# A change to a kernel

A Trainium2 kernel in Tile. Each change is traced through the code before it is run; then its result is given, and at the end why.

## The inputs

From the reference program:

~~~python
D_MODEL = 2048
BATCH = 1
SEQ = 256
DEPTH = 1
DEC_BATCH = 8
DEC_SEQ = 4
PAST_LEN = 2048
PAGE_SIZE = 128
HEAD_DIM = 64
D_RWKV = D_MODEL // 2
N_HEADS = D_RWKV // HEAD_DIM
RANK_W = 64
RANK_A = 64
RANK_G = 160
D_SHIFT = 3 * D_RWKV + RANK_W + RANK_A + RANK_G
D_POOL = D_MODEL // 2
POOL_WINDOWS = (2, 4, 8, 16)
N_POOL_GROUPS = len(POOL_WINDOWS)
POOL_GROUP = D_POOL // N_POOL_GROUPS
POOL_HIST = max(POOL_WINDOWS) - 1
D_IN = D_SHIFT + D_POOL + 2 * D_MODEL
D_FF = 5632
CONV_W = 3
NORM_EPS = 1e-6
GN_EPS = 64e-5
kernel_name = 'rwkv7_pool_gated_hybrid_step'
_first_inputs = setup_inputs
_narrow_inputs = setup_inputs
~~~

The reference program's inputs, by name, type and shape:

~~~text
x_prompt: float32 [1, 256, 2048]
x_sample: float32 [8, 4, 2048]
state_shift: float32 [1, 8, 1, 3360]
state_wkv: float32 [1, 8, 16, 64, 64]
state_pool: float32 [1, 8, 15, 1024]
state_conv: float32 [1, 8, 2, 5632]
norm_pre_mix: float32 [1, 2048]
w_in: float32 [1, 2048, 8480]
mu_shift: float32 [1, 3360]
w0: float32 [1, 1024]
w2: float32 [1, 64, 1024]
a0: float32 [1, 1024]
a2: float32 [1, 64, 1024]
g2: float32 [1, 160, 1024]
k_k: float32 [1, 1024]
k_a: float32 [1, 1024]
r_k: float32 [1, 16, 64]
lnx_w: float32 [1, 1024]
lnx_b: float32 [1, 1024]
w_branch_a: float32 [1, 1024, 2048]
pool_w: float32 [1, 4, 256, 256]
pool_scale: float32 [1, 1024]
w_branch_b: float32 [1, 1024, 2048]
w_out: float32 [1, 2048, 2048]
norm_post_mix: float32 [1, 2048]
norm_pre_ffn: float32 [1, 2048]
w_ffn_in: float32 [1, 2048, 11264]
conv_w: float32 [1, 3, 5632]
conv_b: float32 [1, 5632]
w_ffn_out: float32 [1, 5632, 2048]
norm_post_ffn: float32 [1, 2048]
~~~

## The kernel

This version passes the check below. Parts that the changes do not touch are left out, as marked.

~~~python
import math
from contextlib import ExitStack
import numpy as np
import concourse.bass as bass
import concourse.tile as tile
from concourse import mybir
from concourse._compat import with_exitstack
F32 = mybir.dt.float32
F32R = mybir.dt.float32r
AF = mybir.ActivationFunctionType
ALU = mybir.AluOpType
AX = mybir.AxisListType
PSUM = bass.MemoryType.PSUM
DRAM = bass.MemoryType.DRAM
P = 128
D = 2048
KD = D // P
TP = 256
NB = 8
NS = 4
N = TP + NB * NS
DR = 1024
DP = 1024
DFF = 5632
NF = DFF // P
C = 64
NCH = TP // C
# ... lines 28 to 31 left out
HIST = 15
EPS = 1e-6
GN_EPS = 64e-5
DCY = -0.5 * math.exp(-0.5)
# ... lines 36 to 44 stand in the diff
    ("rkv", 1), ("pool", 1), ("rkv", 1), ("b", 16), ("rkv", 1), ("gate", 6), ("rkv", 1), ("gate", 10), ("ga", 15),
)
THIRDS = ((0, 16), (16, 16), (32, 12))
VEC = {}
_o = 0
for _n, _w in (
    ("g1", 16), ("mu", NZ), ("w0", 8), ("a0", 8), ("kk", 8), ("ka", 8), ("rk", 8), ("lw", 8), ("lb", 8),
    ("psc", 8), ("g2", 16), ("g3", 16), ("cw0", NF), ("cw1", NF), ("cw2", NF), ("cb", NF), ("g4", 16),
# ... lines 53 to 58 left out
for _n, _w in (
    ("ident", 128), ("ones", 128), ("bones", 128), ("gmask", 128), ("smask", 64), ("bmask", 8),
    ("scan", TP), ("inv0", 256), ("icnt", 16), ("eps", 1), ("gneps", 1), ("urow", 1),
# ... lines 62 to 73 left out
    same = (p[:, None] // 64 == p[None, :] // 64).astype(np.float32)
# ... lines 75 to 92 left out
def hybrid_step(ctx: ExitStack, tc: tile.TileContext, t):
    nc = tc.nc
    act, dve, pool, pe = nc.scalar, nc.vector, nc.gpsimd, nc.tensor
    cst = ctx.enter_context(tc.tile_pool(name="cst", bufs=1))
    wp = ctx.enter_context(tc.tile_pool(name="wp", bufs=3))
    xp = ctx.enter_context(tc.tile_pool(name="xp", bufs=1))
    psa = ctx.enter_context(tc.tile_pool(name="psa", bufs=3, space=PSUM))
    psb = ctx.enter_context(tc.tile_pool(name="psb", bufs=3, space=PSUM))
    psg = ctx.enter_context(tc.tile_pool(name="psg", bufs=2, space=PSUM))
# ... lines 102 to 109 left out
    def add_together(aps, nk=KD):
        us = [[] for _ in aps]
        for k0 in range(0, nk, 4):
            for a, u in zip(aps, us):
                u.append(len(units))
                units.append((a[:, k0:k0 + 4, :], 4))
        return us
    w_in = t["w_in"]
    seq_lo = add_together([w_in[24], w_in[25], t["w_g1"], w_in[26], w_in[27]])
    seq_pool, seq_pw, seq_rkv, seq_zgb, seq_bb, seq_zga = {}, {}, seq_lo[3:], [], [], []
    for kind, n in ORDER:
        for _ in range(n):
            if kind == "rkv":
                first = len(seq_rkv)
                seq_rkv += [add_units(w_in[26 + i], KD) for i in range(first, first + 6 - first % 6)]
            elif kind == "pool":
                for q, m in enumerate(PORDER):
                    seq_pool[m] = add_units(w_in[m], KD)
                    if q % 2 == 0 and q:
                        seq_pw[PORDER[q - 1] // 2] = add_units(t["pool_w"][:, 4 * (PORDER[q - 1] // 2):][:, :4], 4)
                seq_zga.append(add_units(w_in[50], KD))
                seq_pw[PORDER[-1] // 2] = add_units(t["pool_w"][:, 4 * (PORDER[-1] // 2):][:, :4], 4)
            elif kind == "b":
                seq_bb.append(add_units(t["w_branch_b"][len(seq_bb)], 8))
            elif kind == "gate":
                seq_zgb.append(add_units(w_in[8 + len(seq_zgb)], KD))
            else:
                seq_zga.append(add_units(w_in[50 + len(seq_zga)], KD))
    seq_ba = add_together([t["w_branch_a"][j] for j in range(BT)], 8)
    seq_ba += [add_units(t["w_branch_a"][j], 8) for j in range(BT, 16)]
    seq_out = [add_units(t["w_out"][j], KD) for j in range(16)]
    wf = t["w_ffn_in"]
    seq_ffn = []
# ... lines 143 to 155 stand in the diff
            if i in (4, 4 + 5, 4 + 10):
                x_load((i - 4) // 5 + 1)
            ap, nk = units[i]
            m = ap.shape[2]
            w = wp.tile([P, UK, P], F32, tag="raw", name="raw", bufs=7)
            if i:
                nc.sync.dma_start(out=w[:, :nk, :m], in_=ap)
            raw[i] = w
            cursor["load"] += 1
    def split_to(u):
        while cursor["split"] <= min(u, len(units) - 1):
            i = cursor["split"]
            load_to(i)
# ... lines 169 to 176 stand in the diff
            parts[i] = (hi, lo)
            cursor["split"] += 1
    later, lanes = [], []
    def defer(fn, slots=1):
        later.append([slots, fn])
# ... lines 182 to 184 left out
    class Lane:
        def __init__(self):
            self.todo, self.wait, self.until = [], 0, None
            lanes.append(self)
        def step(self):
# ... lines 190 to 207 left out
    def advance(half=False):
        if half:
            lane2.step()
            return
        for e in later:
            e[0] -= 1
        while later and later[0][0] <= 0:
            later.pop(0)[1]()
        for lane in lanes:
            lane.step()
    def drain_side():
        drain_later()
        while any(lane.todo for lane in lanes):
            for lane in lanes:
                lane.step()
    lane1, lane2, lane3 = Lane(), Lane(), Lane()
    def three(ps, hi, lo, xh, xl, start, stop):
        pe.matmul(ps, hi, xh, start=start, stop=False)
# ... lines 226 to 233 stand in the diff
        m, nk = units[u][0].shape[2], units[u][1]
        for j in range(nk):
            three(ps[:m, :N], hi[:, j, :m], lo[:, j, :m], xh[k + j], xl[k + j], k + j == 0, k + j == n - 1)
            if j % 4 == 3 or j == nk - 1:
                advance()
            elif j % 4 == 1:
                advance(True)
        return k + nk
    def dense(us, xh, xl):
        ps = psa.tile([P, 512], F32, tag="acc", name="acc")
        n = sum(units[u][1] for u in us)
        k = 0
        for u in us:
            k = dense_unit(ps, u, xh, xl, k, n)
        return ps
    def dense_together(uss, xh, xl, pools):
        pss = [p.tile([P, 512], F32, tag=tag, name="acc") for p, tag in pools]
# ... lines 251 to 256 stand in the diff
    xe = ExitStack()
    xr_p = xe.enter_context(tc.tile_pool(name="xr", bufs=1, side="right"))
    nc.scalar.dma_start(out=vec, in_=t["vec"])
# ... lines 260 to 264 left out
    def x_load(q):
        xq = xr_p.tile([P, 4, N], F32, name=f"xr{q}")
        xr.extend(xq[:, i] for i in range(4))
        if q == 0:
            load_to(0)
# ... lines 270 to 272 left out
            load_to(1)
# ... lines 274 to 277 left out
    load_to(15)
    def v_(name, i, n=1):
        return vec[:, VEC[name] + i:VEC[name] + i + n]
    def c_(name):
# ... lines 282 to 291 stand in the diff
    def exact_parts(h, l, src, held=False):
        i = act.copy(out=h, in_=src)
        if held:
            pin(i)
        dve.tensor_tensor(l, src, h.bitcast(F32), op=ALU.subtract)
    def rstd_of(sums, name, where):
        ps = psb.tile([P, 512], F32, tag="s", name="ps_rstd")
        for i, a in enumerate(sums):
            pe.matmul(ps[:, :N], ones, a, start=i == 0, stop=i == len(sums) - 1)
        r = where.tile([P, N], F32, tag=f"rstd_{name}", name=f"rstd_{name}")
        act.activation(out=r, in_=ps[:, :N], func=AF.Sqrt, scale=1.0 / D, bias=c_("eps"))
        dve.reciprocal(r, r)
        return r
    TC = N // 3
    def rstd_spread(sums, where, between=()):
        ps = psb.tile([P, 3, 2], F32, tag="s", name="ps_sum")
        for i, a in enumerate(sums):
            for c in range(3):
                pin(pe.matmul(ps[0:TC, c], a[:, c * TC:(c + 1) * TC], ones[:, 0:2],
                              start=i == 0 and c == 0, stop=i == len(sums) - 1 and c == 2))
            if i < len(between):
                between[i]()
        q = where.tile([TC, 3, 1], F32, tag="rq", name="rq")
        pin(act.activation(out=q, in_=ps[0:TC, :, 0:1], func=AF.Sqrt, scale=1.0 / D, bias=c_("eps")[0:TC]))
        pin(dve.reciprocal(q, q))
        dg = where.tile([TC, 3, TC], F32, tag="dg", name="dg")
        pin(dve.tensor_tensor(
            dg, ident[0:TC, 0:TC].unsqueeze(1).to_broadcast([TC, 3, TC]), q.to_broadcast([TC, 3, TC]), op=ALU.mult
        ))
        pr = psb.tile([P, 512], F32, tag="s", name="ps_spread")
        pin(pe.matmul(pr[:, :N], ones[0:TC], dg.rearrange("p c t -> p (c t)"), start=True, stop=True))
        return pr[:, :N]
    acc = cst.tile([P, N], F32, tag="acc1", name="acc1")
    xh, xl = [None] * KD, [None] * KD
    norms = {}
    def first_parts(k):
        xh[k], xl[k] = scaled_parts(k, xr[k], v_("g1", k))
    def first_squares(k):
# ... lines 330 to 332 left out
        sq = xr_p.tile([P, N], F32, tag="sq", name="sq", bufs=3)
        act.activation(out=sq, in_=xr[k], func=AF.Square)
        pool.tensor_tensor(acc, acc, sq, op=ALU.add)
# ... lines 336 to 355 left out
    pss = dense_together(seq_lo, xh, xl, [(psb, "s"), (psg, "g"), (psg, "g"), (psa, "acc"), (psa, "acc")])
# ... lines 357 to 368 left out
    def shift_mix(z, ps, m, out, then=None):
# ... lines 370 to 394 left out
    def then_g(z):
        act.activation(out=z, in_=z, func=AF.Tanh, scale=0.5)
        dve.tensor_scalar(z, z, 0.5, 0.5, op0=ALU.mult, op1=ALU.add)
# ... lines 398 to 400 left out
    def then_g1():
        then_g(zg1)
        act.copy(out=zg1_s, in_=zg1)
        dve.tensor_tensor(zg1_s[32:64], zg1[32:64], zg1_s[32:64].bitcast(F32), op=ALU.subtract)
    pool.memset(sh_out[:, 26, :], 0.0)
    shift_mix(24, pss[0], P, zwa, then_wa)
    shift_mix(25, pss[1], P, zg0, then_g0)
    drain_later()
    shift_mix(26, pss[2], 96, zg1, then_g1)
    xe.close()
    pe2, pe3 = ExitStack(), ExitStack()
    kp = pe2.enter_context(tc.tile_pool(name="kp", bufs=1, side="right"))
    G = 2
    W2 = [P, G, N]
    NC2 = NCH * G
    HALF = (slice(0, 64), slice(64, 128))
    VR = (slice(0, 32), slice(64, 96))
    UR = (slice(32, 64), slice(96, 128))
    def arow(par, blk):
        o = (64 if par == 0 else 0) + 32 * blk
# ... lines 421 to 426 stand in the diff
        kkr = kp.tile(W2, F32, tag="t2", name="kkr")
        sq = kp.tile(W2, F32, tag="t3", name="sq")
        for i in range(G):
            pin(act.activation(out=kkr[:, i], in_=kx[:, i], func=AF.Copy, scale=v_("kk", p0 + i)))
        act.activation(out=sq, in_=kkr, func=AF.Square)
# ... lines 432 to 437 left out
        for i in range(G):
            m = p0 + i
            for dst, h, row in ((thw, HALF[0], 0), (tha, HALF[1], 1)):
                ps = psb.tile([P, 512], F32, tag="s", name="ps_w")
# ... lines 442 to 463 stand in the diff
        cum = kp.tile(W2, F32, tag="t3", name="cum")
        for i in range(G):
            dve.tensor_tensor_scan(cum[:, i, :TP], c_("scan"), ld[:, i, :TP], 0.0, op0=ALU.mult, op1=ALU.add)
        pool.tensor_copy(cum[:, :, TP:TP + NB], ld[:, :, TP:TP + NB])
        for s in range(1, NS):
            o = TP + s * NB
            pool.tensor_tensor(cum[:, :, o:o + NB], cum[:, :, o - NB:o], ld[:, :, o:o + NB], op=ALU.add)
# ... lines 471 to 476 left out
        act.activation(out=eN, in_=cum, func=AF.Exp, scale=-1.0)
# ... lines 478 to 480 left out
        pool.tensor_copy(dch, eP[:, :, C - 1:TP:C])
        pool.tensor_copy(dsm, eP[:, :, N - NB:])
        kq = kp.tile(W2, F32, tag="t5", name="kq")
        for i in range(G):
            m = p0 + i
            dve.tensor_scalar(
                kq[:, i], tha[:, i], der[:, 2, m:m + 1], der[:, 3, m:m + 1], op0=ALU.mult, op1=ALU.add
# ... lines 488 to 493 left out
        AR = (k2[0] if g % 2 else kp).tile([P, 2, G, N], F32, tag="AR", name="AR")
# ... lines 495 to 500 left out
        KB = kp.tile([P, NCH, G, 2, C], F32, tag="KB", name="KB")
        KBs = kp.tile([P, G, 2, 32], F32, tag="KBs", name="KBs")
# ... lines 503 to 506 left out
        for eng, src, flip in ((dve, kq, 0), (pool, bb, 1)):
            for par in range(2):
                h, slot = HALF[par], par ^ flip
                eng.tensor_tensor(
                    KB[h, :, :, slot, :].rearrange("p c g t -> p g c t"),
                    src[h, :, :TP].rearrange("p g (c t) -> p g c t", c=NCH),
                    eN[h, :, :TP].rearrange("p g (c t) -> p g c t", c=NCH),
                    op=ALU.mult,
                )
        for slot, src in enumerate((kq, bb)):
            pool.tensor_tensor(KBs[:, :, slot, :], src[:, :, TP:], eN[:, :, TP:], op=ALU.mult)
        ready[g] = (vv, AR, KB, KBs, wr, dch, dsm)
# ... lines 519 to 523 left out
        for i in range(G):
            ps = psb.tile([P, 512], F32, tag="s", name="ps_b")
            pe.matmul(ps[:, :N], bones_r, rh[:, i], start=True, stop=False)
            pe.matmul(ps[:, :N], bones_r, rl[:, i], start=False, stop=True)
            dve.tensor_tensor(bv[:, i], ps[:, :N], vv[:, i], op=ALU.mult)
            act.activation(out=bv[:, i], in_=bv[:, i], func=AF.Identity, bias=v_("lb", p0 + i))
            bvs[g, i] = bv[:, i]
    arms = []
# ... lines 532 to 538 stand in the diff
        Gm = kp.tile([P, 2, NC2, 2 * C], F32, tag="Gm", name="Gm")
        gm = c_("gmask").unsqueeze(1).to_broadcast([P, 2 * G, 2 * C])
        for c2 in range(0, NCH, 2):
# ... lines 542 to 555 stand in the diff
        dA = drm.tile([32, 32, 32], F32, tag="dA", name="dA")
        dW = drm.tile([32, 32, 32], F32, tag="dW", name="dW")
        for par in range(2):
            o = HALF[1 - par]
            pool.tensor_tensor(
                Gm[o, par, :, C:], Gm[o, par, :, C:], wr[o, :NC2].to_broadcast([64, NC2, C]), op=ALU.mult
            )
            for blk in range(2):
                q = par * 16 + blk * 8
                pool.dma_start(
                    out=dA[q:q + 8].rearrange("q i t -> i q t"), in_=Gm[arow(par, blk), par, :, C + 32 * blk:C + 32 * blk + 32]
                )
        BK = kp.tile([P, NC2, 2 * C], F32, tag="BK", name="BK")
        for c2 in range(0, NCH, 2):
            ps = psb.tile([P, 512], F32, tag="s", name="ps_t")
            for j in range(4):
                c, i = c2 + j // 2, j % 2
                pe.transpose(ps[:, j * P:(j + 1) * P], KB[:, c, i].rearrange("p s t -> p (s t)"), ident)
            act.copy(out=BK[:, c2 * G:(c2 + 2) * G].rearrange("p a t -> p (a t)"), in_=ps)
        yield 2
        UV = kp.tile([P, NC2, 2, C], F32, tag="UV", name="UV")
        UV0 = kp.tile([P, G, C], F32, tag="UV0", name="UV0")
        ps = psb.tile([P, 512], F32, tag="s", name="ps_v")
        for c in range(NCH):
            for i, par in heads:
                h = HALF[par]
                o = (c * G + i) * C
# ... lines 583 to 594 stand in the diff
            nc.sync.dma_start(out=Ab[rg::4], in_=dA)
        S0 = kp.tile([P, G, NB, C], F32, tag="S0", name="S0")
        nc.sync.dma_start(out=S0, in_=t["st_wkv"][:, p0:p0 + G])
        def inverse():
            yield 2 * IWAIT
            pin(dve.memset(Ab.rearrange("p a b -> p (a b)")[:, 0:1024:33], 1.0))
            wt = kp.tile([P, 2, 8, 32], F32, tag="inv", name="wt")
            Wb, tmp = wt[:, 0], wt[:, 1]
            dve.tensor_copy(Wb, c_("inv0").rearrange("p (a b) -> p a b", a=8))
            work = 0
            for tt in range(1, 32):
                n = tt + 1
                dve.tensor_tensor(
                    tmp[:, :, :n], Wb[:, :, :n], Ab[:, :n, tt].unsqueeze(1).to_broadcast([P, 8, n]), op=ALU.mult
# ... lines 609 to 617 stand in the diff
        yield from inverse()
        low = kp.tile([P, 2, G * P], F32, tag="Ab", name="low")
        g2a, g2b = low[:, 0], low[0:96, 1]
        nc.sync.dma_start(out=g2a, in_=t["g2a"][:, gc])
        nc.sync.dma_start(out=g2b, in_=t["g2b"][:, gc])
        W = kp.tile([P, NC2, C], F32, tag="W", name="W")
        pool.memset(W, 0.0)
        for par in range(2):
# ... lines 626 to 631 left out
        if g == 0:
            arms.append(k2[0].tile([P, G, NB * (C + 1)], F32, tag="arm", name="arm"))
            pool.memset(arms[0], 0.0)
        arm = arms[0]
        Yt = k2[0].tile([P, NC2 + G, C], F32, tag="Yt", name="Yt")
        def sample():
            for i in range(G):
                pool.tensor_copy(
                    arm[:, i].rearrange("p (b x) -> p b x", b=NB)[:, :, 0:2 * NS * NB]
                    .rearrange("p b (a s e) -> p b a s e", a=2, e=NB)[:, :, :, :, 0],
                    AR[:, :, i, TP:].rearrange("p a (s b) -> p b a s", b=NB),
                )
            KBd = kp.tile([P, G, 2, 32], F32, tag="X", name="KBd", bufs=2)
            for i in range(G):
                pool.tensor_tensor(
                    KBd[:, i].rearrange("p s (t b) -> p (s t) b", b=NB),
                    KBs[:, i].rearrange("p s (t b) -> p (s t) b", b=NB),
# ... lines 649 to 680 stand in the diff
                )
            yield
            UVs = kp.tile([P, G, C], F32, tag="UVs", name="UVs")
            for s in range(NS + 1):
                psl = psb.tile([P, G, C], F32, tag="s", name="ps_sl")
                src = UVs if s else UV0
                for i, par in heads:
                    h = HALF[par]
                    pin(pe.matmul(psl[h, i], Gs[h, i], src[h, i], start=True, stop=True))
                if s < NS:
                    dve.scalar_tensor_tensor(UVs, psl, c_("urow"), UV0, op0=ALU.mult, op1=ALU.add)
                else:
                    dve.tensor_tensor(Yt[:, NC2:], psl, Xs, op=ALU.add)
                yield
            uxs = []
            for i in range(G):
                ux = k2[0].tile([P, NB, C], F32, tag="ux", name="ux", bufs=2)
                pool.tensor_tensor(
                    ux, UVs[:, i].unsqueeze(1).to_broadcast([P, NB, C]),
                    c_("bmask").unsqueeze(2).to_broadcast([P, NB, C]), op=ALU.mult,
                )
                uxs.append(ux)
            yield
# ... lines 704 to 721 stand in the diff
            pin(dve.transpose(out=Td[arow(par, 0)], in_=W[arow(par, 0), :, 0:32]))
        yield 3
        ps = psb.tile([P, 512], F32, tag="s", name="ps_q")
        for a in range(NC2):
            for par in range(2):
                r0, r1 = arow(par, 0), arow(par, 1)
                pin(pe.matmul(
                    ps[r1, a * 32:(a + 1) * 32], Gm[r0, par, a, C + 32:], Td[r0, a, :], start=True, stop=True,
                    tile_position=(r0.start, r1.start),
                ))
        for par in range(2):
            r1 = arow(par, 1)
            act.copy(out=QT[r1].rearrange("p a b -> p (a b)"), in_=ps[r1, 0:NC2 * 32])
        yield 3
        ps = psb.tile([P, 512], F32, tag="s", name="ps_w12")
        for a in range(NC2):
            for par in range(2):
                r0, r1 = arow(par, 0), arow(par, 1)
                pe.matmul(
                    ps[r0, a * 32:(a + 1) * 32], QT[r1, a, :], W[r1, a, 32:64], start=True, stop=True,
                    tile_position=(r1.start, r0.start),
                )
        for par in range(2):
# ... lines 745 to 748 left out
        def chain():
            S = None
            for c in range(NCH):
# ... lines 752 to 760 left out
                X = kp.tile([P, G, C], F32, tag="X", name="X", bufs=2)
                act.copy(out=X.rearrange("p g v -> p (g v)"), in_=psx[:, :G * C])
                yield
                psu = psb.tile([P, 512], F32, tag="s", name="ps_u")
                for i, par in heads:
                    o = HALF[1 - par]
                    pe.matmul(psu[o, i * C:(i + 1) * C], W[o, c * G + i, :], X[o, i, :], start=True, stop=True)
                for par in range(2):
                    o = HALF[1 - par]
                    dve.tensor_tensor(
                        UV[o, c * G:(c + 1) * G, par, :], psu[o, :G * C].rearrange("p (g v) -> p g v", v=C),
                        wr[o, c * G:(c + 1) * G].to_broadcast([64, G, C]), op=ALU.mult,
                    )
                yield
                pss = psb.tile([P, 512], F32, tag="s", name="ps_s")
                for i, par in heads:
                    pe.matmul(pss[HALF[par], i * C:(i + 1) * C], BK[:, c * G + i, par * C:(par + 1) * C], UV[:, c * G + i, par, :], start=True, stop=True)
                Sn = kp.tile([P, G, C], F32, tag="S", name="S", bufs=2)
                dec = dch[:, :, c:c + 1].to_broadcast([P, G, C])
                pv = pss[:, :G * C].rearrange("p (g v) -> p g v", v=C)
                if c:
                    dve.tensor_tensor(Sn, S, pv, op=ALU.add)
# ... lines 783 to 801 stand in the diff
            for e in list(run):
                try:
                    next(e)
# ... lines 805 to 807 left out
        S = state[0]
        pool.dma_start(out=t["o_pwkv"][:, p0:p0 + G, :], in_=S)
# ... lines 810 to 812 left out
        pin(act.copy(out=gb_s, in_=g2b))
        dve.tensor_tensor(gb_s[64:96], g2b[64:96], gb_s[64:96].bitcast(F32), op=ALU.subtract)
        def finish():
            NY = NC2 + G
            st = kp.tile([P, NY, 1], F32, tag="st", name="st")
            dve.tensor_reduce(out=st, in_=Yt, op=ALU.add, axis=AX.X)
            dve.tensor_scalar(st, st, 1.0 / C, None, op0=ALU.mult)
            dve.tensor_tensor(Yt, Yt, st.to_broadcast([P, NY, C]), op=ALU.subtract)
            q2 = kp.tile([P, NY, C], F32, tag="BK", name="q2")
            act.activation(out=q2, in_=Yt, func=AF.Square)
            yield
            dve.tensor_reduce(out=st, in_=q2, op=ALU.add, axis=AX.X)
            act.activation(out=st, in_=st, func=AF.Sqrt, scale=1.0 / C, bias=c_("gneps"))
            dve.reciprocal(st, st)
            dve.tensor_tensor(Yt, Yt, st.to_broadcast([P, NY, C]), op=ALU.mult)
            yield 2
            Yc = k2[0].tile(W2, F32, tag="Yc", name="Yc")
            for i in range(G):
                m = p0 + i
# ... lines 832 to 842 stand in the diff
                m = p0 + i
                ms = slice(i * P, (i + 1) * P)
                ps = psb.tile([P, 512], F32, tag="s", name="ps_gate")
                three(ps[:, :N], ga_h[:, ms], ga_l[:, ms], zg0_h, zg0_l, True, False)
# ... lines 847 to 851 left out
        lane3.todo.append(finish())
    bones_r = zp_.tile([P, P], F32R, name="bones_r")
    act.copy(out=bones_r, in_=c_("bones"))
# ... lines 855 to 857 left out
    def rkv(g):
        lora = kp.tile([P, G * P], F32, tag="lora", name="lora")
        nc.sync.dma_start(out=lora, in_=t["lora"][:, G * g * P:G * (g + 1) * P])
        tl = {n: kp.tile(W2, F32, tag=n, name=n, bufs=2) for n in ("rr", "kx", "vv")}
        for zi, n in enumerate(("rr", "kx", "vv")):
            for i in range(G):
                ps = pss[3 + i] if g == 0 and zi == 0 else dense(seq_rkv[g * 6 + zi * 2 + i], xh, xl)
# ... lines 865 to 911 left out
    def pool_product(gi):
        u = seq_pw[gi][0]
        hi, lo = take(u)
        for b in range(2):
            m = 2 * gi + b
            ps = psa.tile([P, 512], F32, tag="acc", name="acc")
# ... lines 918 to 924 left out
    def pooling(_):
# ... lines 926 to 933 left out
        k2.append(pe3.enter_context(tc.tile_pool(name="k2", bufs=1)))
    def product_b(j):
        ps = dense(seq_bb[j], [y[0] for y in yb], [y[1] for y in yb])
        bj = ga_p.tile([P, N], F32, tag="th", name="bj")
        act.copy(out=bj, in_=ps[:, :N])
        pool.dma_start(out=mB[j], in_=bj)
    def tanh_gate(us, then):
        ps = dense(us, xh, xl)
# ... lines 942 to 965 left out
        for _ in range(n):
# ... lines 967 to 970 left out
    pba = [p.tile([P, 512], F32, tag=tag, name="acc") for p, tag in [(psa, "acc")] * 3 + [(psg, "g")] * 2]
# ... lines 972 to 976 left out
    ep = ctx.enter_context(tc.tile_pool(name="ep", bufs=1, side="right"))
# ... lines 978 to 981 left out
    def fetch(j):
        if j < 16:
# ... lines 984 to 987 left out
            tin.append((a, b))
    for j in range(FA):
        fetch(j)
    for j in range(16):
# ... lines 992 to 998 left out
        dve.scalar_tensor_tensor(th, th, 1.0, ps[:, :N], op0=ALU.add, op1=ALU.mult)
        pool.tensor_tensor(th, th, mb, op=ALU.add)
        h, l = scaled_parts(j, th, 0.5, mp)
        mh.append(h)
        ml.append(l)
    ye.close()
    hp = ctx.enter_context(tc.tile_pool(name="hp", bufs=1))
    ch = hp.tile([P, NF, 2 * NB], F32, tag="ch", name="ch")
    hc = hp.tile([P, NF, 2 * NB], F32, tag="hc", name="hc")
    cout = hp.tile([P, NF, 2 + 2 * NB], F32, tag="cout", name="cout")
    pool.dma_start(out=ch, in_=t["st_conv"])
    pool.tensor_tensor(hc, ch, v_("cw0", 0, NF).unsqueeze(2).to_broadcast([P, NF, 2 * NB]), op=ALU.mult)
    pool.tensor_tensor(
# ... lines 1012 to 1017 stand in the diff
        pool.dma_start(out=xq, in_=t["xT"][:, 4 * q:4 * q + 4, :])
        x2 += [xq[:, i] for i in range(4)]
        x2q.append(xq)
    def square(src, name="sq"):
        sq = ep.tile([P, N], F32, tag="sq", name=name, bufs=3)
        act.activation(out=sq, in_=src, func=AF.Square)
        return sq
    warm = ep.tile([P, 1], F32, tag="warm", name="warm")
# ... lines 1026 to 1031 stand in the diff
        o = oq[:, j % 4]
        if j == 0:
            act.activation(out=acc2, in_=ps[:, :N], func=AF.Square)
        else:
            sq = square(ps[:, :N])
            if j < 15:
                dve.tensor_tensor(acc2, acc2, sq, op=ALU.add)
# ... lines 1039 to 1054 stand in the diff
        else:
            sq = square(x2[k])
            dve.tensor_tensor(acc3, acc3, sq, op=ALU.add)
    def second():
        for k in range(4, KD):
# ... lines 1060 to 1069 stand in the diff
    lane1.todo.append(second())
    fp = ctx.enter_context(tc.tile_pool(name="fp", bufs=1))
    def gate_part(f, ps):
        gt = fp.tile([P, N], F32, tag="gt", name="gt", bufs=2)
        cv = fp.tile([P, N], F32, tag="cv", name="cv", bufs=3)
        dve.tensor_tensor(gt, ps[:, :N], rst3, op=ALU.mult)
        act.activation(out=cv, in_=gt, func=AF.Identity, scale=v_("cw2", f), bias=v_("cb", f))
        def conv():
            pool.tensor_copy(cout[:, f, 0:2], gt[:, TP - 2:TP])
            pool.tensor_copy(cout[:, f, 2:], gt[:, N - 2 * NB:])
            for w, s in ((v_("cw1", f), 1), (v_("cw0", f), 2)):
                b = s * NB
                dve.scalar_tensor_tensor(cv[:, s:TP], gt[:, 0:TP - s], w, cv[:, s:TP], op0=ALU.mult, op1=ALU.add)
                dve.scalar_tensor_tensor(cv[:, TP + b:], gt[:, TP:N - b], w, cv[:, TP + b:], op0=ALU.mult, op1=ALU.add)
            dve.tensor_tensor(cv[:, TP:TP + 2 * NB], cv[:, TP:TP + 2 * NB], hc[:, f, :], op=ALU.add)
# ... lines 1085 to 1088 left out
    def up_part(cv, ps):
# ... lines 1090 to 1092 left out
        act.copy(out=h, in_=cv)
        defer(lambda: dve.tensor_tensor(l, cv, h.bitcast(F32), op=ALU.subtract), 1)
        return h, l
    f_sb, fq = [None] * 16, []
    acc4 = ep.tile([P, N], F32, tag="accn", name="acc4")
    for third, (f0, nf) in enumerate(THIRDS):
# ... lines 1099 to 1108 stand in the diff
                drain_later()
                ahl.append(up_part(cv, pss[2 * fi + 1]))
            else:
                cv = gate_part(f0 + fi, dense(ins[fi][0], xh, xl))
                ahl.append(up_part(cv, dense(ins[fi][1], xh, xl)))
        ah, al = [a[0] for a in ahl], [a[1] for a in ahl]
        drain_later()
        if third == len(THIRDS) - 1:
            tc.keep_in_program_order(act.activation(out=warm, in_=c_("eps"), func=AF.Sqrt))
        for j in range(16):
            ps = dense(outs[j], ah, al)
            if third == 0:
                if j % 4 == 0:
                    fq.append(ep.tile([P, 4, N], F32, tag=f"f{j // 4}", name=f"f{j // 4}"))
                f_sb[j] = fq[-1][:, j % 4]
                act.copy(out=f_sb[j], in_=ps[:, :N])
            else:
                dve.tensor_tensor(f_sb[j], f_sb[j], ps[:, :N], op=ALU.add)
            if third == len(THIRDS) - 1:
                if j == 0:
                    act.activation(out=acc4, in_=f_sb[j], func=AF.Square)
                else:
                    sq = square(f_sb[j])
                    if j < 15:
                        pool.tensor_tensor(acc4, acc4, sq, op=ALU.add)
# ... lines 1134 to 1163 stand in the diff
    "o_pwkv": (P, 8, C),
    "o_swkv": (P, 8, NB, C),
    "o_ppool": (P, 8, HIST),
    "o_spool": (P, 8, HIST * NB),
    "o_conv": (P, NF, 2 + 2 * NB),
# ... lines 1169 to 1177 left out
def layout(inputs):
# ... lines 1179 to 1182 left out
    out["xT"] = x.T.reshape(KD, P, N).transpose(1, 0, 2)
# ... lines 1184 to 1208 left out
    for name, src in (("w0", "w0"), ("a0", "a0"), ("kk", "k_k"), ("ka", "k_a"), ("lw", "lnx_w"), ("lb", "lnx_b"),
                      ("psc", "pool_scale"), ("g2", "norm_post_mix"), ("g3", "norm_pre_ffn"), ("cb", "conv_b"),
                      ("g4", "norm_post_ffn")):
# ... lines 1212 to 1258 left out
~~~

## The check

Each version is built for the chip and then run in the instruction-level simulator with its race detector on. The run must end, and the outputs must be finite and agree with the reference within bounds. A version can fail by a data race, a semaphore race, a deadlock, NaN or inf, wrong values, a read of memory that it has not written, or a refusal by the build. The simulator fills memory that was never written with NaN and refuses most reads of bytes that still belong to an earlier tile. Tile gives a tile its slot at its first write; tiles of one tag take their slots in the order in which the code first writes them, while other ready work may be reordered; a deadlock over slots is found when the kernel is built.

## Change 1, to the kernel above

~~~diff
--- before.py
+++ after.py
@@ -36,9 +36,10 @@
 UK = 4
 AHEAD = 3
 FA = 2
+TOG = 3
 BT = 5
 IWAIT = 3
-IWORK = 300
+IWORK = 370
 STEP = 3
 WWAIT = 6
 ORDER = (
@@ -143,13 +144,14 @@
     for f0, nf in THIRDS:
         ins = []
         if f0 == 0:
-            u = add_together([wf[0], wf[NF], wf[1], wf[NF + 1]])
-            ins = [(u[0], u[1]), (u[2], u[3])]
+            u = add_together([wf[f + o] for f in range(TOG) for o in (0, NF)])
+            ins = [(u[2 * f], u[2 * f + 1]) for f in range(TOG)]
         ins += [(add_units(wf[f], KD), add_units(wf[NF + f], KD)) for f in range(f0 + len(ins), f0 + nf)]
         outs = [add_units(t["w_ffn_out"][j][:, f0:f0 + nf, :], nf) for j in range(16)]
         seq_ffn.append((ins, outs))
     raw, parts = {}, {}
     cursor = {"load": 0, "split": 0}
+    late_pool, look = [], [3]
     def load_to(u):
         while cursor["load"] <= min(u, len(units) - 1):
             i = cursor["load"]
@@ -169,8 +171,9 @@
             ap, nk = units[i]
             m = ap.shape[2]
             w = raw.pop(i)
-            hi = wp.tile([P, UK, P], F32R, tag="whi", name="whi", bufs=4)
-            lo = wp.tile([P, UK, P], F32R, tag="wlo", name="wlo", bufs=4)
+            where = late_pool[0] if late_pool and i % 2 else wp
+            hi = where.tile([P, UK, P], F32R, tag="whi", name="whi", bufs=4)
+            lo = where.tile([P, UK, P], F32R, tag="wlo", name="wlo", bufs=4)
             for a, b in ((0, 4),) if i == 0 else ((0, nk),):
                 act.copy(out=hi[:, a:b, :m], in_=w[:, a:b, :m])
                 dve.tensor_tensor(lo[:, a:b, :m], w[:, a:b, :m], hi[:, a:b, :m].bitcast(F32), op=ALU.subtract)
@@ -226,8 +229,8 @@
         pe.matmul(ps, hi, xl, start=False, stop=False)
         pe.matmul(ps, lo, xh, start=False, stop=stop)
     def take(u):
-        split_to(u + 3)
-        load_to(u + 9)
+        split_to(u + look[0])
+        load_to(u + look[0] + 6)
         return parts.pop(u)
     def dense_unit(ps, u, xh, xl, k, n):
         hi, lo = take(u)
@@ -251,6 +254,21 @@
         for c in range(len(uss[0])):
             for ps, us in zip(pss, uss):
                 dense_unit(ps, us[c], xh, xl, 4 * c, KD)
+        return pss
+    def dense_by_k(uss, xh, xl, pools):
+        pss = [p.tile([P, 512], F32, tag=tag, name="acc") for p, tag in pools]
+        for c in range(len(uss[0])):
+            w = []
+            step = 2 if c else 1
+            for j0 in range(0, 4, step):
+                for i, (ps, us) in enumerate(zip(pss, uss)):
+                    if j0 == 0:
+                        w.append(take(us[c]))
+                    for j in range(j0, j0 + step):
+                        k = 4 * c + j
+                        three(ps[:, :N], w[i][0][:, j], w[i][1][:, j], xh[k], xl[k], k == 0, k == KD - 1)
+                    if j0 + step == 4:
+                        advance()
         return pss
     vec = cst.tile([P, NVEC], F32, name="vec")
     con = cst.tile([P, NCON], F32, name="con")
@@ -282,10 +300,10 @@
         o, w = CON[name]
         return con[:, o:o + w]
     ident, ones = c_("ident"), c_("ones")
-    last = [None]
+    last, last_hi = [None], [None]
     def scaled_parts(k, src, scale, where=xp):
         h, l = (where.tile([P, N], F32R, tag=f"x{p}{k}", name=f"x{p}{k}") for p in "hl")
-        act.activation(out=h, in_=src, func=AF.Copy, scale=scale)
+        last_hi[0] = act.activation(out=h, in_=src, func=AF.Copy, scale=scale)
         last[0] = dve.scalar_tensor_tensor(l, src, scale, h.bitcast(F32), op0=ALU.mult, op1=ALU.subtract)
         return h, l
     pin = tc.keep_in_program_order
@@ -421,6 +439,8 @@
         return slice(o, o + 32)
     WQ = pool
     heads = [(i, par) for i in range(G) for par in range(2)]
+    def side(i, par):
+        return par ^ (i % 2)
     ready, past, k2 = {}, set(), []
     def front(g, rr, kx, vv, lora):
         p0 = G * g
@@ -442,22 +462,25 @@
                 ms = slice(i * P, (i + 1) * P)
                 three(ps[:, :N], lo_h[h, ms], lo_l[h, ms], zwa_h[h], zwa_l[h], True, True)
                 act.activation(out=dst[:, i], in_=ps[:, :N], func=AF.Tanh, scale=0.5, bias=der[:, row, m:m + 1])
-        ps = psb.tile([P, NC2 + G, 2], F32, tag="s", name="ps_n")
+        ps = psb.tile([P, NC2, 2], F32, tag="s", name="ps_n")
         for i, par in heads:
             h, o = HALF[par], HALF[1 - par]
             for c in range(NCH):
                 pe.matmul(ps[o, c * G + i], sq[h, i, c * C:(c + 1) * C], ones[h, 0:2], start=True, stop=True)
+        psn = [psb.tile([P, 2], F32, tag="s", name="ps_ns") for _ in range(G)]
         for i, par in heads:
             h = HALF[par]
-            pe.matmul(ps[UR[par], NC2 + i], sq[h, i, TP:], ones[h, 0:2], start=True, stop=True,
-                      tile_position=(h.start, UR[par].start))
+            r = UR[side(i, par)]
+            pe.matmul(psn[i][r], sq[h, i, TP:], ones[h, 0:2], start=True, stop=True,
+                      tile_position=(h.start, r.start))
         wr = kp.tile([P, NC2 + G, 1], F32, tag="wr", name="wr", bufs=2)
         pool.memset(wr[:, NC2:], 1.0)
-        dve.tensor_scalar(wr[:, :NC2], ps[:, :NC2, 0:1], 1e-24, None, op0=ALU.max)
+        dve.tensor_scalar(wr[:, :NC2], ps[:, :, 0:1], 1e-24, None, op0=ALU.max)
         dve.reciprocal(wr[:, :NC2], wr[:, :NC2])
-        for par in range(2):
-            dve.tensor_scalar(wr[UR[par], NC2:], ps[UR[par], NC2:, 0:1], 1e-24, None, op0=ALU.max)
-            dve.reciprocal(wr[UR[par], NC2:], wr[UR[par], NC2:])
+        for r in UR:
+            for i in range(G):
+                dve.tensor_scalar(wr[r, NC2 + i], psn[i][r, 0:1], 1e-24, None, op0=ALU.max)
+            dve.reciprocal(wr[r, NC2:], wr[r, NC2:])
         yield
         ld = thw
         dve.tensor_scalar(ld, thw, DCY, DCY, op0=ALU.mult, op1=ALU.add)
@@ -532,7 +555,7 @@
     bvs = {}
     def late(g):
         yield lambda: g in ready
-        yield 4
+        yield 4 if g else 9
         p0 = G * g
         gc = slice(p0 * P, (p0 + G) * P)
         vv, AR, KB, KBs, wr, dch, dsm = ready[g]
@@ -542,14 +565,13 @@
             pss = [psg.tile([P, 2 * G, 2 * C], F32, tag="g", name="ps_g") for _ in range(2)]
             for dc in range(2):
                 c = c2 + dc
-                for i, par in heads:
-                    h = HALF[par]
-                    pin(pe.matmul(
-                        pss[par][:, dc * G + i, :],
-                        KB[h, c, i, :, :].rearrange("p s t -> p (s t)"),
-                        AR[h, :, i, c * C:(c + 1) * C],
-                        start=True, stop=True,
-                    ))
+                for i in range(G):
+                    for par, slot in ((0, 0), (1, 1), (0, 1), (1, 0)):
+                        h = HALF[par]
+                        pin(pe.matmul(
+                            pss[par][HALF[slot], dc * G + i, :], KB[h, c, i, slot, :], AR[h, :, i, c * C:(c + 1) * C],
+                            start=True, stop=True,
+                        ))
             for par in range(2):
                 dve.tensor_tensor(Gm[:, par, c2 * G:(c2 + 2) * G], pss[par], gm, op=ALU.mult)
             yield 2
@@ -583,12 +605,13 @@
                 pe.matmul(ps[h, o:o + C], vv[h, i, c * C:(c + 1) * C], ident[h, h], start=True, stop=True)
         for par in range(2):
             act.copy(out=UV[HALF[par], :, par, :], in_=ps[HALF[par]].rearrange("p (a v) -> p a v", v=C))
-        psv = psb.tile([P, G, C], F32, tag="s", name="ps_sv")
+        psv = [psb.tile([P, C], F32, tag="s", name="ps_sv") for _ in range(G)]
         for i, par in heads:
-            h = HALF[par]
-            pe.matmul(psv[VR[par], i], vv[h, i, TP:], ident[h, h], start=True, stop=True, tile_position=(h.start, VR[par].start))
-        for par in range(2):
-            act.copy(out=UV0[VR[par]], in_=psv[VR[par]])
+            h, r = HALF[par], VR[side(i, par)]
+            pe.matmul(psv[i][r], vv[h, i, TP:], ident[h, h], start=True, stop=True, tile_position=(h.start, r.start))
+        for i in range(G):
+            for r in VR:
+                act.copy(out=UV0[r, i], in_=psv[i][r])
         yield 3
         Ab = kp.tile([P, 32, 32], F32, tag="Ab", name="Ab")
         for rg in range(4):
@@ -609,9 +632,9 @@
                 )
                 dve.tensor_reduce(out=Wb[:, :, tt], in_=tmp[:, :, :n], op=ALU.add, axis=AX.X)
                 work += 120 + 16 * n
-                if work > IWORK:
-                    work = 0
-                    yield
+                if work >= IWORK:
+                    yield work // IWORK
+                    work %= IWORK
             WQ.dma_start(
                 out=dW.rearrange("q (r i) t -> (q r) (i t)", r=4), in_=Wb.rearrange("p i t -> p (i t)")
             )
@@ -649,32 +672,32 @@
                     dsm[:, i].unsqueeze(1).to_broadcast([P, 2 * NS, NB]), op=ALU.mult,
                 )
             yield
-            ps = psb.tile([P, 3, G, C], F32, tag="s", name="ps_sg")
+            pst = [psg.tile([P, 3, C], F32, tag="g", name="ps_sg") for _ in range(G)]
             for i, par in heads:
-                h = HALF[par]
-                pin(pe.matmul(ps[h, 0, i], KBs[h, i].rearrange("p s t -> p (s t)"), AR[h, :, i, TP:], start=True, stop=True))
+                h, q = HALF[par], HALF[side(i, par)]
+                pin(pe.matmul(pst[i][q, 0], KBs[h, i].rearrange("p s t -> p (s t)"), AR[h, :, i, TP:], start=True, stop=True))
             for i, par in heads:
-                h = HALF[par]
-                pin(pe.matmul(ps[h, 1, i], KBd[h, i].rearrange("p s t -> p (s t)"), ident[h, h], start=True, stop=True))
-            for i in range(G):
-                for b in range(NB):
-                    for par in range(2):
-                        h = HALF[par]
-                        pin(pe.matmul(ps[h, 2, i], arm[h, i, b * C:(b + 1) * C], S0[h, i, b, :], start=b == 0, stop=b == NB - 1))
+                h, q = HALF[par], HALF[side(i, par)]
+                pin(pe.matmul(pst[i][q, 1], KBd[h, i].rearrange("p s t -> p (s t)"), ident[h, h], start=True, stop=True))
+            for b in range(NB):
+                for i, par in heads:
+                    h, q = HALF[par], HALF[side(i, par)]
+                    pin(pe.matmul(pst[i][q, 2], arm[h, i, b * C:(b + 1) * C], S0[h, i, b, :], start=b == 0, stop=b == NB - 1))
             past.add(g)
             yield
             Gs = kp.tile([P, G, 2 * 32], F32, tag="Gs", name="Gs")
             BKs = kp.tile([P, G, C], F32, tag="BKs", name="BKs")
             Xs = kp.tile([P, G, C], F32, tag="Xs", name="Xs")
-            pin(act.copy(out=Xs, in_=ps[:, 2]))
+            for i in range(G):
+                pin(act.copy(out=Xs[:, i], in_=pst[i][:, 2]))
             for i in range(G):
                 dve.scalar_tensor_tensor(
-                    Gs[:, i], ps[:, 0, i], wr[:, NC2 + i], c_("smask"), op0=ALU.mult, op1=ALU.mult
+                    Gs[:, i], pst[i][:, 0], wr[:, NC2 + i], c_("smask"), op0=ALU.mult, op1=ALU.mult
                 )
             for r in UR:
                 act.copy(out=UV0[r], in_=Xs[r])
             for i in range(G):
-                act.activation(out=BKs[:, i], in_=ps[:, 1, i], func=AF.Copy, scale=wr[:, NC2 + i])
+                act.activation(out=BKs[:, i], in_=pst[i][:, 1], func=AF.Copy, scale=wr[:, NC2 + i])
             for i in range(G):
                 pool.tensor_tensor(
                     S0[:, i], S0[:, i], dsm[:, i].unsqueeze(2).to_broadcast([P, NB, C]), op=ALU.mult
@@ -704,18 +727,17 @@
             yield
             psts = []
             for i in range(G):
-                pst = psb.tile([P, NB, C], F32, tag="s", name="ps_st")
-                for par in range(2):
-                    h = HALF[par]
-                    pin(pe.matmul(pst[h], BKs[h, i], uxs[i][h], start=True, stop=True))
-                psts.append(pst)
+                psts.append(psb.tile([P, NB, C], F32, tag="s", name="ps_st"))
+            for i, par in heads:
+                h, q = HALF[par], HALF[side(i, par)]
+                pin(pe.matmul(psts[i][h], BKs[q, i], uxs[i][q], start=True, stop=True))
             for i in range(G):
                 dve.tensor_tensor(S0[:, i], S0[:, i], psts[i], op=ALU.add)
                 pool.dma_start(out=t["o_swkv"][:, p0 + i], in_=S0[:, i])
             yield
         smp = sample()
         next(smp)
-        yield 2 * WWAIT + (0 if g else 16)
+        yield 2 * WWAIT + (0 if g else 11)
         tq = kp.tile([P, 2, NC2, 32], F32, tag="inv", name="tq")
         Td, QT = tq[:, 0], tq[:, 1]
         for par in range(2):
@@ -783,19 +805,23 @@
                     dve.tensor_tensor(Sn, Sn, dec, op=ALU.mult)
                 else:
                     dve.tensor_tensor(Sn, pv, dec, op=ALU.mult)
-                psy = psb.tile([P, 512], F32, tag="s", name="ps_y")
+                psy = [p.tile([P, 512], F32, tag=tag, name="ps_y") for p, tag in ((psb, "s"), (psg, "g"))]
+                for i, par in heads:
+                    pe.matmul(
+                        psy[i][HALF[side(i, par)], 0:C], Gm[:, par, c * G + i, 0:C], UV[:, c * G + i, par, :],
+                        start=True, stop=c == 0,
+                    )
                 if c:
                     for i, par in heads:
                         h = HALF[par]
-                        pe.matmul(psy[h, i * C:(i + 1) * C], AR[h, 0, i, c * C:(c + 1) * C], S[h, i, :], start=i == 0, stop=False)
-                for i, par in heads:
-                    pe.matmul(
-                        psy[HALF[par], i * C:(i + 1) * C], Gm[:, par, c * G + i, 0:C], UV[:, c * G + i, par, :],
-                        start=c == 0 and i == 0, stop=i == G - 1,
-                    )
+                        pe.matmul(
+                            psy[i][HALF[side(i, par)], 0:C], AR[h, 0, i, c * C:(c + 1) * C], S[h, i, :],
+                            start=False, stop=True,
+                        )
                 S = Sn
                 yield
-                pin(act.copy(out=Yt[:, c * G:(c + 1) * G].rearrange("p g v -> p (g v)"), in_=psy[:, :G * C]))
+                for i in range(G):
+                    pin(act.copy(out=Yt[:, c * G + i], in_=psy[i][:, 0:C]))
             state.append(S)
         run = [chain(), smp]
         while run:
@@ -832,11 +858,11 @@
                 ps = psb.tile([P, 512], F32, tag="s", name="ps_yt")
                 for c in range(NCH):
                     for par in range(2):
-                        h = HALF[par]
-                        pe.matmul(ps[h, c * C:(c + 1) * C], Yt[h, c * G + i, :], ident[h, h], start=True, stop=True)
+                        h, q = HALF[par], HALF[side(i, par)]
+                        pe.matmul(ps[h, c * C:(c + 1) * C], Yt[q, c * G + i, :], ident[q, q], start=True, stop=True)
                 for par in range(2):
-                    h, r = HALF[par], slice(64 * par, 64 * par + 32)
-                    pe.matmul(ps[h, TP:N], Yt[r, NC2 + i, :], ident[r, r], start=True, stop=True, tile_position=(h.start, h.start))
+                    h, r = HALF[par], VR[side(i, par)]
+                    pe.matmul(ps[h, TP:N], Yt[r, NC2 + i, :], ident[r, r], start=True, stop=True, tile_position=(r.start, h.start))
                 dve.scalar_tensor_tensor(Yc[:, i], ps[:, :N], v_("lw", m), bvs.pop((g, i)), op0=ALU.mult, op1=ALU.add)
             yield
             for i in range(G):
@@ -1012,6 +1038,7 @@
         ch[:, :, NB:], ch[:, :, NB:], v_("cw1", 0, NF).unsqueeze(2).to_broadcast([P, NF, NB]), op=ALU.mult
     )
     pool.tensor_tensor(hc[:, :, :NB], hc[:, :, :NB], ch[:, :, NB:], op=ALU.add)
+    wp2 = ctx.enter_context(tc.tile_pool(name="wp2", bufs=4))
     x2, x2q, og = [], [], []
     for q in range(4):
         xq = ep.tile([P, 4, N], F32, tag=f"x2{q}", name=f"x2{q}")
@@ -1026,6 +1053,9 @@
     tc.keep_in_program_order(act.activation(out=warm, in_=c_("eps"), func=AF.Sqrt))
     acc2 = ep.tile([P, N], F32, tag="accn", name="acc2")
     for j in range(16):
+        if j == 14:
+            look[0] = 2 * TOG
+            late_pool.append(wp2)
         ps = dense(seq_out[j], mh, ml)
         if j % 4 == 0:
             oq = ep.tile([P, 4, N], F32, tag=f"f{j // 4}", name=f"og{j // 4}")
@@ -1039,16 +1069,17 @@
         act.activation(out=o, in_=ps[:, :N], func=AF.Copy, scale=v_("g2", j))
         og.append(o)
     me.close()
-    rst2 = rstd_of([acc2, sq], "post", ep)
+    rst2 = rstd_spread([acc2, sq], ep)
     acc3 = ep.tile([P, N], F32, tag="accn3", name="acc3")
     xh, xl = [None] * KD, [None] * KD
-    paced = {}
+    paced, ends = {}, []
     def second_parts(k):
-        with tc.issue_after(paced[k - AHEAD]) if k >= AHEAD else ExitStack():
+        with tc.issue_after(paced[k - AHEAD] if k >= AHEAD else ends[0]) if k else ExitStack():
             dve.tensor_tensor(og[k], og[k], rst2, op=ALU.mult)
-        (dve if k < 2 or k % 4 == 0 else pool).tensor_tensor(x2[k], x2[k], og[k], op=ALU.add)
+        a = (dve if k < 2 or k % 4 == 0 else pool).tensor_tensor(x2[k], x2[k], og[k], op=ALU.add)
         xh[k], xl[k] = scaled_parts(k, x2[k], v_("g3", k))
         paced[k] = last[0].ins
+        ends[:] = [a.ins]
     def second_squares(k):
         if k == 0:
             act.activation(out=acc3, in_=x2[0], func=AF.Square)
@@ -1060,10 +1091,10 @@
             second_parts(k)
             if k % 2:
                 yield
-        for k in range(KD):
-            second_squares(k)
-            if k % 4 == 3:
-                yield
+        with tc.issue_after(last[0].ins), tc.issue_after(last_hi[0].ins):
+            for k in range(KD):
+                second_squares(k)
+        yield
         norms["ffn"] = rstd_of([acc3], "ffn", ep)
     for k in range(4):
         second_parts(k)
@@ -1099,10 +1130,12 @@
         ins, outs = seq_ffn[third]
         ahl = []
         for fi in range(nf):
-            if third == 0 and fi < 2:
+            if third == 0 and fi < TOG:
                 if fi == 0:
-                    uss = [u for pair in ins[:2] for u in pair]
-                    pss = dense_together(uss, xh, xl, [(psa, "acc")] * 2 + [(psg, "g")] * 2)
+                    uss = [u for pair in ins[:TOG] for u in pair]
+                    pss = dense_by_k(uss, xh, xl, [(psa, "acc")] * 3 + [(psg, "g")] * 2 + [(psb, "s")])
+                    look[0] = 3
+                    late_pool.clear()
                     drain_side()
                     rst3 = norms["ffn"]
                 cv = gate_part(f0 + fi, pss[2 * fi])
@@ -1134,30 +1167,35 @@
                 if j < 15:
                     act.activation(out=f_sb[j], in_=f_sb[j], func=AF.Copy, scale=v_("g4", j))
     pool.dma_start(out=t["o_conv"], in_=cout)
-    banks = [(psg, "g"), (psg, "g"), (psa, "acc"), (psa, "acc"), (psb, "s"), (psa, "acc"), (psg, "g"), (psg, "g")]
+    on_pe = {0: psg, 1: psg, 2: psa, 4: psa, 5: psa, 8: psb, 9: psg, 14: psg, 15: psa}
+    on_dve = (11, 12, 13)
+    tags = {id(psg): "g", id(psa): "acc", id(psb): "s"}
     sums = {}
     def residual(*js):
         for j in js:
-            p, tag = banks[j // 4 * 2 + j % 4]
-            sums[j] = p.tile([P, 512], F32, tag=tag, name="ps_y")
+            sums[j] = on_pe[j].tile([P, 512], F32, tag=tags[id(on_pe[j])], name="ps_y")
             pin(pe.matmul(sums[j][:, :N], ident, x2[j], start=True, stop=False))
-    rst4 = rstd_spread([acc4, sq], ep, [lambda: residual(0, 1), lambda: residual(4)])
+    def store(j, n=1):
+        nc.sync.dma_start(out=t["o_y"][:, j:j + n, :], in_=fq[j // 4][:, j % 4:j % 4 + n])
+    rst4 = rstd_spread([acc4, sq], ep, [lambda: residual(0, 1), lambda: residual(2, 4)])
     pin(act.activation(out=f_sb[15], in_=f_sb[15], func=AF.Copy, scale=v_("g4", 15)))
     residual(5, 8)
     for q in range(4):
         pin(dve.tensor_tensor(fq[q], fq[q], rst4.unsqueeze(1).to_broadcast([P, 4, N]), op=ALU.mult))
-        for i in range(2):
-            j = 4 * q + i
+    for j in range(16):
+        if j in on_pe:
             if j not in sums:
                 residual(j)
             pin(pe.matmul(sums[j][:, :N], ident, f_sb[j], start=False, stop=True))
             pin(act.copy(out=f_sb[j], in_=sums[j][:, :N]))
-        nc.sync.dma_start(out=t["o_y"][:, 4 * q:4 * q + 2, :], in_=fq[q][:, 0:2])
-        for i in range(2, 4):
-            j = 4 * q + i
-            eng = pool if i == 2 or q == 0 else dve
-            pin(eng.tensor_tensor(f_sb[j], f_sb[j], x2[j], op=ALU.add))
-            nc.sync.dma_start(out=t["o_y"][:, j, :], in_=f_sb[j])
+        else:
+            pin((dve if j in on_dve else pool).tensor_tensor(f_sb[j], f_sb[j], x2[j], op=ALU.add))
+        for k in {2: (9,), 5: (14,), 8: (15,)}.get(j, ()):
+            residual(k)
+        if j in (1, 5, 9, 15):
+            store(j - 1, 2)
+        elif j not in (0, 4, 8, 14):
+            store(j)
 _OUTS = {
     "o_y": (P, KD, N),
     "o_shift": (P, NZ, 1 + NB),
~~~

### Trace

1. Hunks in order.
   - Constants: `TOG = 3`, `IWORK` 300 to 370. FFN units are added six together.
   - `split_to`: from `late_pool` on, odd units go to a second pool, tags `whi`/`wlo`, 4 bufs.
   - `take`: lookahead comes from `look`. `dense_by_k` is new.
   - `scaled_parts` also records `last_hi`.
   - `side(i, par)` picks the output half in `front`, `psv`, `sample` and `psy`, and the input half in `finish`.
   - `ps_n` loses its sample columns to two `psn` tiles (psb). Gm matmuls are split by slot. `psv` becomes two psb tiles, `pst` two psg tiles, `psy` one psb and one psg tile. Waits are retuned.
   - `wp2` is new. `rst2` moves to PSUM through `rstd_spread`. Squares go under `issue_after`. The FFN start uses six banks.
   - The tail has a new split between PE, dve and pool, plus new stores.

2. FFN units. `add_together` over six arrays gives, per k chunk c, units u0+6c to u0+6c+5. `uss` is ordered (f, 0), (f, NF), so `pss[2*fi]` is gate and `pss[2*fi+1]` is up for fi = 0, 1, 2. `dense_by_k` takes `us[c]` in that order. For c=0 the step is 1 (j0 = 0..3); for c=1..3 it is 2 (j0 = 0, 2). k runs over 0..15 once per bank, with `k == 0` starting and `k == KD - 1` stopping. Each bank gets 16 products.

3. Is `xh[4]` set in time? `advance()` runs when `j0 + step == 4`, so six times after chunk 0, and `second()` emits two k per step starting at k=4. Two steps cover chunk 1, and six reach k=15. How `Lane.step` counts is left out, but the former four advances fed the same generator. Closed on the printed yields.

4. Can the weight slots deadlock? Chunk 0 holds u0..u0+5 to its end. `take(u0+2)` splits u0+8, of u0's parity, while u0, u0+2, u0+4 and u0+6 fill that pool's four slots. The write waits for u0's last matmul, emitted later. That matmul needs only splits u0..u0+5 and `xh[0..3]`, all written earlier. At the worst, u0+11 waits for u0+3, again chunk 0. No edge runs back.

5. Raw tiles: loads reach u+12 and splits u+6, so six tiles are unsplit and a seventh is being split; `bufs=7` fits. u0+14 reuses the slot of u0+7, which was split before it.

6. Entering the mode at j=14: with base b, wp holds b-1..b+2. `take(b)` splits b+3..b+6, two of them in wp, replacing b-1 and b. Unit b's matmuls need nothing newer. Leaving: after the last FFN-together take the cursor stands at u0+30. Later splits in wp replace 22, 24, 26 and 28; u0+33 is asked for at `take(u0+30)`, after 28 is consumed. Closed.

7. Six accumulators: psa 3, psg 2, psb 1. `rst2` is now the `ps_spread` tile in psb, read until k=15's multiply. psb order is ps_sum, ps_spread, acc, ps_rstd. The fourth takes ps_sum's slot, free once the Sqrt has read it. Three live tiles, three slots. `dve.tensor_tensor(og[k], og[k], rst2)` has only one PSUM input, which the Trainium skill allows in its PSUM page. Tags `rq` and `dg` already exist in `ep` for rst4.

8. `issue_after`: k=0 has none; k=1 and 2 follow the add of k-1, which is on dve for k-1 = 0, 1; k≥3 follows `paced[k-3]`. The squares follow k=15's l on dve and h on act, and neither of those needs a square. The `with` contains no yield. No cycle.

9. `psn`: (i, par) to (row, column) gives (0,0):(0,32), (0,1):(64,96), (1,0):(0,96), (1,1):(64,32). Do two row tiles meet in one bank and quadrant? In one shared bank, (0,0) and (1,1) both at 32 would. `psn[i]` separates i, so each bank has one row tile per quadrant. Both UR ranges are written before `psn[i][r, 0:1]` is read. wr's other rows come from the memset. ps_n, psn0 and psn1 fill three psb slots, and ps_n's dve read does not need psn1.

10. Gm: `pss[par][HALF[slot]]` from `KB[h,c,i,slot]` puts slot 0 in rows 0:64 and slot 1 in 64:128, as the former 128-wide product did. The free size is 2·64 = 128. Bank par receives only row tile par, and the order (0,0),(1,1),(0,1),(1,0) alternates banks. Every half is written before the gm multiply.

11. Sample path, i=1, par=0: h = 0:64, q = 64:128. KBs and KBd contract on h and write q; arm with S0 likewise. `psv` writes VR[1] = 64:96 and the norm UR[1] = 96:128, so slot rows agree with V then U inside half q. Gs, UV0, Xs and UVs all stay in q space, and `psl` maps each half to itself. Does state land back in h? `psts[i][h]` uses `BKs[q, i]` and `uxs[i][q]`, giving h, where `S0[h]` lives. Consistent. Each `pst[i]` quadrant is fed by one row tile, and all 128 rows of its three blocks are written.

12. Is arm/S0 accumulation safe? `pst[i][q, 2]` starts at b=0 and stops at b=7. Blocks 0 and 1 share the bank and are complete by then. The first_mm clears bits, not data, per the Trainium skill on PSUM, and no other open group sits in that quadrant.

13. `psy`: for each (i, par) the Gm product starts in `psy[i][q, 0:C]`; for c≥1 the AR·S product adds with start False. Halves par 0 and 1 are different quadrants, so one start does not clear the other. S is still the old state, since `S = Sn` follows. At c=0 stop is True and nothing is added. Yt receives q rows; `finish` transposes `Yt[q]` with `ident[q,q]` into h, and the sample part reads `VR[side]` at (r.start, h.start). Back in h for bvs and Yc.

14. psg in `late`: pst[0] and pst[1] are written in the sample's second step and read in its third. psy appears in the chain's third step, by which time those reads have been issued. Could pba, which takes both psg banks, overlap a running chain? The lines around pba are left out; nothing printed shows an overlap.

15. `yield work // IWORK`: the work is at most 369+632 = 1001, giving at most 2, and numeric yields are already used. `work %= IWORK` keeps the rest. Closed.

16. Tail: psg serves 0, 1, then 9 (after j=2, slot of 0) and 14 (after j=5, slot of 1); psa serves 2, 4, 5, then 15 (after j=8); psb has ps_sum, spread and 8. Each reused bank's pinned act copy precedes the new residual. Stores: pairs 0-1, 4-5, 8-9, 14-15; singles 2, 3, 6, 7, 10, 11, 12, 13. All sixteen once, each after its add. Pool operands 3, 6, 7 and 10 are SBUF.

17. Space: wp2 adds 4·2·2048 = 16 KiB. xp, wp, ep, hp, fp and cst come to roughly 186 KiB, so about 202 KiB against 208. Pools in omitted lines prevent an exact total.

18. No fault follows from the printed lines. The riskiest new access is the swapped half, `BKs[q, i]` into `psts[i][h]`, closed by KBd's product being written to `pst[i][q, 1]`. Remaining doubts are SBUF space and psg use around pba. The forecast is a pass.

Verdict before the run: it passes the check (chance of passing: 80 in 100).

### Result

The version passed the check.

## Why change 1 passed

A near version failed with a data race:

~~~text
PsumBankConflict: PSUM bank conflict (core 0): PE WRITE(ps_n_1198) and the earlier PE WRITE(ps_n_1198) both use PSUM bank 5, partitions 96-127, and nothing orders them: the earlier instruction is PE instruction #514 and engine PE is only synchronized with PE instructions through #487. PSUM collision: two Tensor Engine matmuls from different row tiles (stationary operands at SBUF partitions 64 and 0, tiling mode 64x32) write the same PSUM bank quadrant (partitions 96-127 and 96-127) without ordering. The PE array runs different row tiles of one tiling mode concurrently; on trn2 this is NRT error 1004 (PSUM_COLLISION) at 4 or more fp32 columns per matmul and silently wrong sums at 1-2 columns. [cut]
~~~

From that version to this one:

~~~diff
--- before.py
+++ after.py
@@ -463,21 +463,23 @@
                 three(ps[:, :N], lo_h[h, ms], lo_l[h, ms], zwa_h[h], zwa_l[h], True, True)
                 act.activation(out=dst[:, i], in_=ps[:, :N], func=AF.Tanh, scale=0.5, bias=der[:, row, m:m + 1])
-        ps = psb.tile([P, NC2 + G, 2], F32, tag="s", name="ps_n")
+        ps = psb.tile([P, NC2, 2], F32, tag="s", name="ps_n")
         for i, par in heads:
             h, o = HALF[par], HALF[1 - par]
             for c in range(NCH):
                 pe.matmul(ps[o, c * G + i], sq[h, i, c * C:(c + 1) * C], ones[h, 0:2], start=True, stop=True)
+        psn = [psb.tile([P, 2], F32, tag="s", name="ps_ns") for _ in range(G)]
         for i, par in heads:
             h = HALF[par]
             r = UR[side(i, par)]
-            pe.matmul(ps[r, NC2 + i], sq[h, i, TP:], ones[h, 0:2], start=True, stop=True,
+            pe.matmul(psn[i][r], sq[h, i, TP:], ones[h, 0:2], start=True, stop=True,
                       tile_position=(h.start, r.start))
         wr = kp.tile([P, NC2 + G, 1], F32, tag="wr", name="wr", bufs=2)
         pool.memset(wr[:, NC2:], 1.0)
-        dve.tensor_scalar(wr[:, :NC2], ps[:, :NC2, 0:1], 1e-24, None, op0=ALU.max)
+        dve.tensor_scalar(wr[:, :NC2], ps[:, :, 0:1], 1e-24, None, op0=ALU.max)
         dve.reciprocal(wr[:, :NC2], wr[:, :NC2])
-        for par in range(2):
-            dve.tensor_scalar(wr[UR[par], NC2:], ps[UR[par], NC2:, 0:1], 1e-24, None, op0=ALU.max)
-            dve.reciprocal(wr[UR[par], NC2:], wr[UR[par], NC2:])
+        for r in UR:
+            for i in range(G):
+                dve.tensor_scalar(wr[r, NC2 + i], psn[i][r, 0:1], 1e-24, None, op0=ALU.max)
+            dve.reciprocal(wr[r, NC2:], wr[r, NC2:])
         yield
         ld = thw
@@ -604,10 +606,11 @@
         for par in range(2):
             act.copy(out=UV[HALF[par], :, par, :], in_=ps[HALF[par]].rearrange("p (a v) -> p a v", v=C))
-        psv = psb.tile([P, G, C], F32, tag="s", name="ps_sv")
+        psv = [psb.tile([P, C], F32, tag="s", name="ps_sv") for _ in range(G)]
         for i, par in heads:
             h, r = HALF[par], VR[side(i, par)]
-            pe.matmul(psv[r, i], vv[h, i, TP:], ident[h, h], start=True, stop=True, tile_position=(h.start, r.start))
-        for par in range(2):
-            act.copy(out=UV0[VR[par]], in_=psv[VR[par]])
+            pe.matmul(psv[i][r], vv[h, i, TP:], ident[h, h], start=True, stop=True, tile_position=(h.start, r.start))
+        for i in range(G):
+            for r in VR:
+                act.copy(out=UV0[r, i], in_=psv[i][r])
         yield 3
         Ab = kp.tile([P, 32, 32], F32, tag="Ab", name="Ab")
@@ -803,9 +806,9 @@
                 else:
                     dve.tensor_tensor(Sn, pv, dec, op=ALU.mult)
-                psy = psb.tile([P, 512], F32, tag="s", name="ps_y")
+                psy = [p.tile([P, 512], F32, tag=tag, name="ps_y") for p, tag in ((psb, "s"), (psg, "g"))]
                 for i, par in heads:
                     pe.matmul(
-                        psy[HALF[side(i, par)], i * C:(i + 1) * C], Gm[:, par, c * G + i, 0:C], UV[:, c * G + i, par, :],
-                        start=i == 0, stop=c == 0 and i == G - 1,
+                        psy[i][HALF[side(i, par)], 0:C], Gm[:, par, c * G + i, 0:C], UV[:, c * G + i, par, :],
+                        start=True, stop=c == 0,
                     )
                 if c:
@@ -813,10 +816,11 @@
                         h = HALF[par]
                         pe.matmul(
-                            psy[HALF[side(i, par)], i * C:(i + 1) * C], AR[h, 0, i, c * C:(c + 1) * C], S[h, i, :],
-                            start=False, stop=i == G - 1,
+                            psy[i][HALF[side(i, par)], 0:C], AR[h, 0, i, c * C:(c + 1) * C], S[h, i, :],
+                            start=False, stop=True,
                         )
                 S = Sn
                 yield
-                pin(act.copy(out=Yt[:, c * G:(c + 1) * G].rearrange("p g v -> p (g v)"), in_=psy[:, :G * C]))
+                for i in range(G):
+                    pin(act.copy(out=Yt[:, c * G + i], in_=psy[i][:, 0:C]))
             state.append(S)
         run = [chain(), smp]
~~~

The swap `side(i, par)` returning `par ^ (i % 2)` could most easily break where both values of i share a PSUM bank. With G = 2, (0,1) has stationary rows at 64 and (1,0) at 0, and both write partitions 96-127 through `UR[side(i, par)]`; (0,0) and (1,1) likewise meet at 32-63. The near version put all four in one `ps_n` tile. Its message names exactly such a pair: stationary partitions 64 and 0, mode 64x32, quadrant 96-127, no ordering.

The rule comes from the message and the PSUM skill page: row tiles of one tiling mode may not write one bank and quadrant concurrently. Here `psn = [psb.tile(...) ... for _ in range(G)]` gives each i its own tile, hence its own bank, so each quadrant there meets one row tile. `psv` is split in the same way.

`psy` is split too. In its shared form, the `AR` products of (0,1) and (1,0) would have met at partitions 64-127, from rows 64 and 0. The near run reports only `ps_n`; failures at `psv` and `psy` are not run.

The kernel before the change shared these banks safely because the output quadrant followed `par` alone, so each quadrant had one row tile within each such group of matmuls.

The trace in hindsight. The forecast was right. Step 9 decided it: it lists the four row and column pairs, asks about two row tiles in one quadrant, and closes on `psn[i]`, the very fault of the near version. Gaps remain: step 11 gives the `psv` rows and step 13 the start bits of `psy`, but neither tests the row tiles of these two in a shared bank, and step 18 ranks the half swap of `BKs` as riskiest instead. Steps 3, 14 and 17 lean on left-out lines (`Lane.step`, the code around `pba`, the remaining pools), and 17's total is a guess. The result settles the space doubt for the build and shows no `psg` conflict in the simulator; the chip is not run.

To carry over. When a change makes the output partitions of tiled matmuls depend on a loop index as well as on the operand half, list (stationary row, output quadrant, bank) for every matmul sharing a PSUM tile, and check that no quadrant of a bank receives two row tiles of one tiling mode without ordering.
